# A change to a kernel

A Trainium2 kernel in raw Bass. Each change is traced through the code before it is run; then its result is given, and at the end why.

## The inputs

From the reference program:

~~~python
D_MODEL = 1024
BATCH = 1
SEQ = 256
DEPTH = 2
GRID_W = 64
CTX_LEN = 256
HEAD_DIM = 64
MLA_HEADS = D_MODEL // (2 * HEAD_DIM)
MLA_Q_RANK = 3 * D_MODEL // 8
MLA_KV_RANK = D_MODEL // 4
MLA_NOPE = HEAD_DIM
MLA_ROPE = HEAD_DIM // 2
MLA_QK = MLA_NOPE + MLA_ROPE
MLA_V = HEAD_DIM
NA_HEADS = D_MODEL // (2 * HEAD_DIM)
NA_WIN_ROWS = 8
NA_WIN_COLS = 16
D_IN = MLA_Q_RANK + MLA_KV_RANK + MLA_ROPE + 3 * NA_HEADS * HEAD_DIM
ROPE_THETA = 10000.0
Q_BLOCK = 128
CONV_WIDTH = 31
PEER_HEADS = 8
PEER_N_KEYS = 128
PEER_N_EXPERTS = PEER_N_KEYS * PEER_N_KEYS
PEER_TOPK = 16
PEER_KEY_DIM = 256
PEER_TOKEN_BLOCK = 128
EPS = 1e-6
CHUNK = 64
RMS_EPS = 1e-6
D_FF = 2816
DA_HEADS = 4
DA_HEAD_DIM = 64
DA_V_DIM = 2 * DA_HEAD_DIM
DA_WIDTH = DA_HEADS * DA_V_DIM
ML_HEADS = 4
ML_QK_DIM = 64
ML_V_DIM = 128
ML_WIDTH = ML_HEADS * ML_V_DIM
ML_CONV = 4
ML_QK_COLS = 2 * ML_HEADS * ML_QK_DIM
MIX_WIDTH = DA_WIDTH + ML_WIDTH
SPLIT_IDX = tuple(int(s) for s in np.cumsum(COLS)[:-1])
def setup_inputs(seed=0):
    out = dict(first_inputs(seed))
    for name, value in second_inputs(seed + 1).items():
        if name != "x":
            out[name + "_2"] = value
    return out
def setup_inputs(seed=0):
    import zlib
    import numpy as np
    out = dict(_drawn_inputs(seed))
    spreads = {}
    factors = {'g_norm1': 2.741,
     'mla_g_qa': 8.0,
     'mla_g_kva': 4.627,
     'mla_g_q': 8.0,
     'mla_g_k': 8.0,
     'na_g_q': 8.0,
     'na_g_k': 8.0,
     'na_rpb': 6.724,
     'conv_b_pw1': 18.234,
     'conv_b_ln': 8.297,
     'ml_conv_b_2': 7.95,
     'g_norm2': 3.027,
     'conv_b_dw': 8.0,
     'conv_g_ln': 2.979,
     'conv_b_pw2': 3.104}
    for name, (base, spread) in spreads.items():
        noise = np.random.default_rng([zlib.crc32(name.encode()), seed]).standard_normal(out[name].shape)
        drawn = base * np.exp(spread * noise) if base else spread * noise
        out[name] = jnp.asarray(drawn.astype(out[name].dtype))
    for name, factor in factors.items():
        out[name] = (out[name] * factor).astype(out[name].dtype)
    return out
~~~

## The kernel

This version passes the check below. Parts that the changes do not touch are left out, as marked.

~~~python
import itertools
import math
from collections import namedtuple
from contextlib import ExitStack
import numpy as np
import concourse.bass as bass
from concourse import mybir
F32 = mybir.dt.float32
F32R = mybir.dt.float32r
U32 = mybir.dt.uint32
ALU = mybir.AluOpType
ACT = mybir.ActivationFunctionType
AX_X = mybir.AxisListType.X
P = 128
D = 1024
KC = D // P
T = 256
TB = T // P
S2 = 2 * T
GRID_W = 64
H = 8
NOPE, ROPE = 64, 32
QK = NOPE + ROPE
# ... lines 24 to 44 left out
WORK_BANKS = [4, 5, 6]
ROW_RING, MOD_ROWS = 7, 80
KEPT = 7
KEPT_QUERIES = list(range(9, 16))
# ... lines 49 to 55 stand in the diff
WAVE_GROUPS = H // GROUP_HEADS
GROUPS = WAVES * WAVE_GROUPS
WAVE_PICKS = WAVE_GROUPS * TOPK
PICKS = GROUPS * TOPK
GLU_COLS = [slice(0, 160), slice(160, 256)]
OUT_COLS = [slice(0, 128), slice(128, 256)]
# ... lines 62 to 81 left out
ADA_PARTS = [(0, 0, 4), (0, 4, 12), (1, 0, 4), (1, 4, 12)]
ADA_TILES = 16
EARLY_ROWS = 5
# ... lines 85 to 87 left out
ALL_BANKS = [4, 5, 6, 7, 0, 1, 2, 3]
# ... lines 89 to 93 left out
AHEAD = 4
# ... lines 95 to 131 left out
        self.bank_set = STREAM_BANKS
# ... lines 133 to 177 left out
def gather_order():
    order = {"pe": {}, "act": {}, "dve": {}}
# ... lines 180 to 193 left out
    for part in range(3):
# ... lines 195 to 223 left out
        step, lag = CHAIN_STEP[b], PW2_LAG[b]
# ... lines 225 to 243 left out
        for part in range(3):
            put("choose", c, part, dve=beat + 1 + max(late - 4, 0) + 2 * part)
        put("exps", c, act=beat + 6 + max(late - 4, 0))
    for v in range(ALL_WAVES):
        if v:
            put("rows", v, pe=WAVE_PICKS * v - 12, act=WAVE_PICKS * v - 10)
        end = WAVE_PICKS * (v + 1)
# ... lines 251 to 257 left out
S0 num3 S1 sub2 S2 T0 S3 sub3 T1 O0 S4 T2 out4 S5 T3 O1 out5 S6 T4 out6 S7 T5 O2 sub0 out7 T6 T7 O3
out0 sub1 out1 out2 out3"""
MIX_ORDER = [(w.rstrip("0123456789"), int(w[len(w.rstrip("0123456789")):])) for w in MIX_ORDER.split()]
MIX_TILED = ("gate", "z", "vl", "vd", "out")
MIX_SPLIT = [(what, i) for what, i in MIX_ORDER if what in ("gate", "z", "vl", "vd")]
SPLITS = len(MIX_SPLIT)
# ... lines 264 to 278 stand in the diff
    for i in range(items + 1):
        if i < items:
            order.append(("T", i))
        if i >= pair and i % pair == 0:
            order.append(("O", i // pair - 1))
        if i + SOFTMAX_AHEAD < items:
            order.append(("S", i + SOFTMAX_AHEAD))
    return order
def make_plan():
    plan = Plan()
    out = {}
    plan.bank_set = [1, 2, 3]
    rows = plan.products(ADA_TILES // 4)
    plan.bank_set = [0]
    out["ada", 0] = rows, plan.product(Use(0, 0, 0))
    plan.bank_set = STREAM_BANKS
# ... lines 295 to 308 left out
    def hn(j):
        a["hn"][j] = [plan.product() for _ in range((2, 4, 4, 4, 4)[j])]
    a["t_kn"] = plan.tiles(4)
    a["kn"] = [plan.product(t) for t in a["t_kn"]]
    hn(0)
    plan.marks.append((plan.index, "values"))
    a["t_vn"] = plan.tiles(4)
    hn(1)
# ... lines 317 to 326 stand in the diff
    a["vm"] += [plan.product() for _ in range(2)]
    a["order"] = attention_order(32, 4)
    plan.bank_set = ALL_BANKS
    for step in a["order"]:
        a[step] = plan.product()
    plan.bank_set = STREAM_BANKS
    plan.marks.append((plan.index, "out"))
# ... lines 334 to 336 left out
    plan.bank_set = [1]
    a = {"norm": plan.product()}
    plan.bank_set = WORK_BANKS
    for beat in range(FIRST_BEAT, END_BEAT):
        for step in ORDER["pe"].get(beat, ()):
# ... lines 342 to 375 left out
    plan.bank_set = STREAM_BANKS
# ... lines 377 to 399 left out
        plan.bank_set = STREAM_BANKS
# ... lines 401 to 404 left out
def bass_two_blocks(nc, stream, ada_in, mod_rows_in, c_rows, x_cols, ctx_cols, cols_in, const_in, tab_attn, tab_mix, rpb_windows, keys_in, kept_in, gain_rows,
                    experts, out):
    plan, PL = make_plan()
    exp_scale_m = QK ** -0.5
    exp_scale_n = NOPE ** -0.5
    with ExitStack() as ctx:
        def sb(name, shape, dt=F32):
            return ctx.enter_context(nc.sbuf_tensor(name, shape, dt))
        def sem(name):
            return ctx.enter_context(nc.semaphore(name))
# ... lines 415 to 418 left out
        with nc.sbuf_tensor("held", [P, KC, D], F32) as held, nc.sbuf_tensor("gated", [P, 2, TOPK, WAVE], F32) as gated:
# ... lines 420 to 433 left out
        small = sb("small", [P, 256])
# ... lines 435 to 443 left out
        def bank(pr):
            return ps[:, pr.bank, :]
        def y_tok(b):
            return ps[:, 2 * b:2 * b + 2, :].rearrange("p b n -> p (b n)")
        def col(name, k=0, n=1, rows=slice(0, P)):
            return cols[rows, COL[name][0] + k:COL[name][0] + k + n]
        def const(name, rows=slice(0, P), a=0, b=None):
# ... lines 451 to 459 left out
        A = carve([("a2", KC * S2), ("ctx", KC * T), ("cq", 3 * T), ("ckv", 2 * S2), ("kr", S2),
                   ("qn", 4 * T), ("kn", 4 * S2), ("vn", 4 * S2), ("qm", H * T), ("km", H * S2), ("vm", 4 * S2),
                   ("tab", 2 * T + TB * T), ("nb", TB * H * T), ("oT", KC * T), ("pt", 2 * 4 * T), ("spare", D), ("krt", S2)])
        mod_flat = mod_rows[:, :, :].rearrange("p q n -> p (q n)")
        ada_first = [held[:, k, :] for k in range(KC)] + \
            [A[name][:, D * k:D * (k + 1)] for name, n in (("qm", 2), ("km", 4), ("vm", 2)) for k in range(n)]
        a2 = A["a2"].rearrange("p (c t) -> p c t", c=KC)
# ... lines 467 to 469 left out
        kr, kr_turn = A["kr"], A["krt"]
        qn = A["qn"].rearrange("p (c t) -> p c t", c=4)
        kn = A["kn"].rearrange("p (c t) -> p c t", c=4)
        vn = A["vn"].rearrange("p (b n) -> p b n", b=4)
        qm = A["qm"].rearrange("p (h t) -> p h t", h=H)
        km = A["km"].rearrange("p (h t) -> p h t", h=H)
        vm = A["vm"].rearrange("p (b n) -> p b n", b=4)
        cos_m, sin_m = A["tab"][:, 0:T], A["tab"][:, T:2 * T]
        na_mask = A["tab"][:, 2 * T:].rearrange("p (b k) -> p b k", b=TB)
        nb = A["nb"].rearrange("p (b r h k) -> p b r h k", b=TB, r=T // GRID_W, h=H)
# ... lines 480 to 486 stand in the diff
        p_turn = [A[name][:, 4 * T * e:4 * T * (e + 1)].rearrange("p (k t) -> p k t", k=4)
                  for name in ("ctx", "pt") for e in range(2)]
        R = carve([("keys", 2 * H * NKEY), ("hb", 2 * D), ("q", 2 * H * T), ("s", 2 * 2 * NKEY), ("s2", 2 * NKEY),
# ... lines 490 to 492 left out
                   ("diag", DIAGS * WAVE), ("y", HALF), ("uv", ARENA_PAIRS * 2 * D),
# ... lines 494 to 552 left out
        gained = M["z"][:, 0:TB * D].rearrange("p (b n) -> p b n", b=TB)
# ... lines 554 to 556 left out
        u_t = M["ut"].rearrange("p (b h) -> p b h", b=TB)
        ml_arg = M["arg"].rearrange("p (b s t) -> p b s t", b=2, s=TB)
        ml_e = M["e"].rearrange("p (b s t) -> p b s t", b=2, s=TB)
# ... lines 560 to 571 stand in the diff
            F_BASE[f] = FF_TILES * f
            W_BASE["ffn", f] = FF_TILES * f
        SPLIT_BASE, PART_BASE = {}, {}
# ... lines 575 to 577 left out
        A_BASE = {key: KC * place for place, key in enumerate(BLOCKS)}
# ... lines 579 to 593 left out
        consts_loaded = sem("consts_loaded")
# ... lines 595 to 597 left out
        table_loaded = sem("table_loaded")
# ... lines 599 to 604 left out
        row_landed = [sem(f"row_landed{r}") for r in range(ROW_RING)]
        row_dot = sem("row_dot")
# ... lines 607 to 617 left out
        latent_normed = sem("latent_normed")
        vn_ready = sem("vn_ready")
        kr_spread = sem("kr_spread")
        head_sq = sem("head_sq")
        head_normed = sem("head_normed")
        rope_done = sem("rope_done")
        nb_ready = sem("nb_ready")
# ... lines 625 to 687 left out
        def wait_product(eng, pr, i=0, back=0):
            sems = tile_done if pr.on_tile else bank_ready
            eng.wait_ge(sems[pr.unit], pr.ready_per * i + (pr.ready - back * pr.ready_per))
        def wait_taken(eng, pr, i=0):
            eng.wait_ge(bank_taken[pr.bank], pr.use + pr.per * i)
# ... lines 693 to 730 left out
        n_tiles = PL["end", phases[-1]]
        block = ctx.enter_context(nc.Block())
        @block.sync
        def _(sp):
# ... lines 735 to 779 left out
            for at, step in plan.marks + [(n_tiles, None)]:
# ... lines 781 to 787 left out
                elif step == "out":
                    wait_product(sp, PL["attn"]["vm"][3])
                    sp.wait_ge(row_dot, MOD_ROWS)
                    sp.dma_start(held[:, :, :], kept_in[0:KC].rearrange("m p n -> p m n")).then_inc(held_loaded, 16)
                elif step == "queries":
                    wait_product(sp, PL["attn"]["O", H - 1])
                    for i in range(KEPT):
                        keep(i, KC + i)
                else:
                    for e in range(2):
                        i = 2 * KEPT_GLU.index(step[2]) + e
                        wait_product(sp, PL["gather", 0]["query", 0, 1, KEPT_QUERIES[i]])
# ... lines 800 to 804 left out
        @block.gpsimd
        def _(pool):
            def weight_rows(first, end):
# ... lines 808 to 881 stand in the diff
                        pool.wait_ge(expert_ready, k // TOPK + 1)
                    if k >= PAIR_RING:
                        pool.wait_ge(v_used, k - PAIR_RING + 1)
                    if k == ARENA_PAIRS:
                        wait_product(pool, PL["gather", 0]["late", KC - 1])
# ... lines 887 to 897 left out
        def _(act):
            act.dma_start(h_res[:, :, :], x_cols).then_inc(x_loaded, 16)
            act.dma_start(con[:, :], const_in).then_inc(consts_loaded, 16)
            act.dma_start(cols[:, COLS_FIRST:NCOL], cols_in[:, COLS_FIRST:NCOL]).then_inc(consts_loaded, 16)
            def load_tables():
                n_rows = T // GRID_W
                act.dma_start(A["tab"], tab_attn).then_inc(table_loaded, 16)
# ... lines 905 to 910 left out
            act.activation(cond[:, :, 0], col("c", 0, KC), ACT.Silu).then_inc(cond_ready, 1)
            act.activation(cond[:, :, 1], col("c_ctx", 0, KC), ACT.Silu).then_inc(cond_ready, 1)
# ... lines 913 to 915 left out
            def ada(part):
                act.preload_act_table_set(ROOT_SET)
                act.wait_ge(consts_loaded, 32)
# ... lines 919 to 925 left out
            def square_input(src, key):
                act.activation(sq[:, :], src, ACT.Square).then_inc(squares_ready, 1)
            logs = [0]
            def inverse_root(pr, dst, n, rows=P):
                wait_product(act, pr)
                act.activation(dst, bank(pr)[0:rows, 0:dst.shape[-1]], ACT.Ln, scale=1.0 / n,
                               bias=const("eps", slice(0, rows))).then_inc(root_log, 1)
# ... lines 933 to 937 left out
            def shift(key, dst, shift_col):
                for c in range(KC):
                    act.wait_ge(scaled_ready, FEEDS[key] - KC + c + 1)
                    act.activation(dst(c), dst(c), ACT.Identity, bias=shift_col(c)).then_inc(a_ready, 1)
            def split_high_half(pl, i, o, half):
                t, _ = stream_tile(pl, i, o)
                part = slice(HALF * half, HALF * (half + 1))
                act.activation(w_hi[:, o % 2, part], weights[:, t.unit, part], ACT.Copy).then_inc(hi_ready, 1)
# ... lines 946 to 978 left out
            def mix_high_half(l, o, half):
                t = PL["mix", l]["t", MIX_SPLIT[o][0], MIX_SPLIT[o][1]]
                part = slice(HALF * half, HALF * (half + 1))
                act.activation(w_hi[:, o % 2, part], weights[:, t.unit, part], ACT.Copy).then_inc(mix_hi, 1)
# ... lines 983 to 985 left out
            def mix_high(l, o):
                mix_landed(l, o)
                for half in range(2):
                    if half and o - 2 < COLUMN_SPLITS:
                        wait_product(act, PL["mix", l][MIX_SPLIT[o - 2]])
# ... lines 991 to 998 left out
            def split_high_input(key, pl, gain_col):
                for c in range(KC):
# ... lines 1001 to 1006 left out
                    act.activation(a_hi[:, c, :], bank(pr)[:, T * i:T * (i + 1)], ACT.Copy,
                                   scale=gain_col(c)).then_inc(a_hi_ready, 1)
# ... lines 1009 to 1018 left out
            def square_chunks(key, added):
                for c in range(KC):
                    added(c)
                    act.activation(squares_of(key, c), h_res[:, c, norm_cols[key]], ACT.Square).then_inc(chunk_squared, 1)
            def square_block(key):
                part = norm_cols[key]
                act.activation(squares[:, :, 0:width(part)], h_res[:, :, part], ACT.Square).then_inc(block_squared, 1)
# ... lines 1026 to 1028 left out
            def attn():
# ... lines 1030 to 1035 left out
                shift("ctx", lambda c: a2[:, c, T:S2], lambda c: mod[:, 0, c, 1:2])
                act.preload_act_table(ACT.Silu)
                act.wait_ge(c_row_loaded, 16)
                act.activation(c_row, c_row, ACT.Silu).then_inc(c_row_ready, 1)
                act.preload_act_table_set(ROOT_SET)
                for m in range(3):
                    copy_product(pl["cq"][m], cq[:, m, :], bank(pl["cq"][m])[:, 0:T])
# ... lines 1043 to 1049 stand in the diff
                act.activation(sq[:, 3 * T:3 * T + 2 * S2], A["ckv"], ACT.Square).then_inc(latent_sq, 1)
                for m in range(4):
                    copy_product(pl["qn"][m], qn[:, m, :], bank(pl["qn"][m])[:, 0:T])
                inverse_root(pl["sum_cq"], rstd[:, 0, :], 3 * P)
                inverse_root(pl["sum_ckv"], kv_rstd, 2 * P)
                def head_square(j):
# ... lines 1056 to 1080 stand in the diff
                    act.activation(q_turn[NOPE:QK, 2 * j:2 * j + 2, :],
                                   bank(pr)[QK:P, :].rearrange("p (h t) -> p h t", h=2), ACT.Copy)
                    copy_product(pr, qm[0:QK, 2 * j:2 * j + 2, :],
                                 bank(pr)[0:QK, :].rearrange("p (h t) -> p h t", h=2))
                wait_taken(act, pl["qup"][3])
                head_square(2)
                def key_copy(h):
                    copy_product(pl["kup"][h], km[0:NOPE, h, :], bank(pl["kup"][h])[0:NOPE, :])
                def value_copies(b):
                    for block in (b, b + 1):
# ... lines 1091 to 1108 stand in the diff
                        ins = act.activation(probs[:, i % AHEAD, :], bank(pr), ACT.Exp,
                                             bias=neg_max[:, i:i + 1], accum_out=row_sum[:, i:i + 1])
                        taken(ins, pr)
                    else:
                        act.activation(probs[:, i % AHEAD, :], shifted[:, i % AHEAD, :], ACT.Exp, scale=-1.0,
                                       bias=neg_max[:, i:i + 1], accum_out=row_sum[:, i:i + 1]).then_inc(exp_ready, 1)
                for what, i in softmax_order(4 * H, 4):
                    pr = pl[what, i]
# ... lines 1117 to 1123 stand in the diff
            def gather():
                pl = PL["gather", 0]
                def pick(k):
                    at = k % PICKS
                    one = slice(at, at + 1)
# ... lines 1129 to 1172 left out
                def fold(v):
# ... lines 1174 to 1176 left out
                    act.activation(y_wave, ps[:, v % 2, :], ACT.Copy).then_inc(y_copied, 1)
# ... lines 1178 to 1186 left out
                def pw1(b, c):
# ... lines 1188 to 1198 left out
                    act.activation(t, t, ACT.Copy, scale=0.5, bias=0.5).then_inc(sig_ready, 1)
                def diags(b, c, part):
                    for j in range(part * TAP_PART, min(TAPS, (part + 1) * TAP_PART)):
# ... lines 1202 to 1208 left out
                        act.activation(tap_diags[:, k % TAP_DIAGS, :], const("ident"), ACT.Copy,
                                       scale=col("w_dw", TAPS * c + j)).then_inc(tap_diag, 1)
# ... lines 1211 to 1215 left out
                def var(b):
                    n = width(OUT_COLS[b])
                    act.wait_ge(centred, 3 * b + 1)
                    act.activation(squares[:, :, 0:n], acc[:, :, 0:n], ACT.Square).then_inc(centred, 1)
# ... lines 1220 to 1222 left out
                def spread(b):
                    act.wait_ge(centred, 3 * b + 3)
                    for c in range(KC):
                        act.activation(a_in[:, c, OUT_COLS[b]], acc[:, c, 0:width(OUT_COLS[b])], ACT.Silu,
                                       scale=col("g_ln", c), bias=col("b_ln", c)).then_inc(conv_act, 1)
# ... lines 1228 to 1245 left out
                square_chunks("first", lambda c: wait_taken(act, PL["attn"]["out"][c]))
# ... lines 1247 to 1310 left out
            def mix(l):
                pl = PL["mix", l]
                place = BLOCKS.index(("mix", l))
                act.dma_start(M["tab"], tab_mix).then_inc(table_loaded, 16)
# ... lines 1315 to 1333 left out
                def values_copy(dst, y0, last):
                    act.wait_ge(mix_used, halves_used(l, MIX_SPLIT.index(last) + 1))
                    for b in range(TB):
                        act.activation(dst[:, b, :], ps[:, y0 + b, :], ACT.Copy).then_inc(v_mix, 1)
# ... lines 1338 to 1363 left out
                act.activation(small[:, 34:36], small[:, 32:34], ACT.Exp).then_inc(lam_exp, 1)
# ... lines 1365 to 1442 left out
        def _(pe):
            def claim(pr, i=0):
                if pr.use > 1:
                    pe.wait_ge(bank_taken[pr.bank], pr.use - 1 + pr.per * i)
# ... lines 1447 to 1510 left out
            def ada(part):
# ... lines 1512 to 1514 left out
                pe.wait_ge(consts_loaded, 32)
# ... lines 1516 to 1528 left out
            def attn():
                pl = PL["attn"]
                def head_sums(j):
                    rows, src, width = heads[j][0:3]
                    pe.wait_ge(head_sq, j + 1)
# ... lines 1534 to 1537 left out
                lat = lambda k: a2[:, k, 0:T]
# ... lines 1539 to 1546 left out
                pe.wait_ge(a_ready, FEEDS["ctx"])
# ... lines 1548 to 1553 left out
                linear(t, bank(pr)[NOPE:P, :], both, b=2 * ROPE).then_inc(tile_done[t.unit], 1)
                for m, t in enumerate(pl["t_qn"]):
                    pr = pl["qn"][m]
                    claim(pr)
                    linear(t, bank(pr)[:, 0:T], lat).then_inc(tile_done[t.unit], 1)
# ... lines 1559 to 1577 left out
                pe.wait_ge(latent_normed, 2)
# ... lines 1579 to 1603 left out
                def values_up(first):
                    for b in range(first, first + 2):
                        pr = pl["vm"][b]
                        claim(pr)
                        for k, t in enumerate(pl["t_kvup"]):
                            ins = pe.matmul(bank(pr), ckv[:, k, P * b:P * (b + 1)],
# ... lines 1610 to 1634 stand in the diff
                            rows = slice(64 * (h % 2), 64 * (h % 2) + 64)
                            q, k = qn[rows, (h - H) // 2, P * qb:P * (qb + 1)], kn[rows, (h - H) // 2, :]
                        finish(pe.matmul(bank(pr), q, k, start=True, stop=True), pr)
                    elif what == "T":
                        pe.wait_ge(probs_ready, i + 1)
                        turn(pr, [(bank(pr)[:, P * k:P * (k + 1)], probs[:, i % AHEAD, P * k:P * (k + 1)], P)
# ... lines 1641 to 1652 left out
                wait_taken(pe, pl["O", H - 1])
# ... lines 1654 to 1881 left out
            def mix(l):
# ... lines 1883 to 1890 left out
                def split_columns(what, c):
                    o, pr = MIX_SPLIT.index((what, c)), pl[what, c]
                    dst = bank(pr)[:, 0:T]
# ... lines 1894 to 1936 left out
                def spread(h):
                    pr = pl["spread", h]
                    claim(pr)
                    finish(pe.matmul(bank(pr), const("sel", slice(0, ML_H), P * h, P * (h + 1)),
                                     grow[0:ML_H, 7:9, :], start=True, stop=True), pr)
# ... lines 1942 to 1962 left out
                def scores(i):
                    h, qb = i // 2, i % 2
# ... lines 1965 to 2013 left out
        def _(dve):
            order = {"n": 0, "i": None, "per": 0}
            def link(ins):
                ins.then_inc(dve_order, 1)
                order["n"] += 1
                n = order["n"]
                dve.wait_ge(dve_order, n if order["i"] is None else order["i"] * order["per"] + n)
# ... lines 2021 to 2026 left out
            dve.wait_ge(consts_loaded, 32)
# ... lines 2028 to 2035 left out
            def ada(part):
                pr = PL["ada", part][1]
                l, first, end = ADA_PARTS[part]
# ... lines 2039 to 2041 left out
                ins = dve.tensor_tensor(mod[:, l, first:first + n],
                                        bank(pr)[:, 0:2 * n].rearrange("p (m e) -> p m e", e=2), bias, ALU.add)
                taken(ins, pr)
                wait_taken(dve, pr)
                gains(part)
            def row_dots(first, end):
                if first == 0:
# ... lines 2049 to 2055 stand in the diff
            def add_bias(l, first, n):
                link(dve.tensor_tensor(mod[:, l, first:first + n, 0], mod[:, l, first:first + n, 0],
                                       col("b_ada", 48 * l + first, n), ALU.add))
            def ada_rows(part):
                l, first, end = ADA_PARTS[part]
                first, n = 4 * first, 4 * (end - first)
                dve.wait_ge(row_dot, sum(ROW_TILES[0:part]))
# ... lines 2063 to 2118 left out
            def post_rows(s):
# ... lines 2120 to 2124 left out
                for b in range(TB):
# ... lines 2126 to 2128 left out
                    dve.scalar_tensor_tensor(out=h_tok[:, b, :], in0=gained[:, b, :], scalar=row_root[:, 3, b:b + 1],
                                             in1=h_tok[:, b, :], op0=ALU.mult, op1=ALU.add).then_inc(rows_added, 1)
# ... lines 2131 to 2135 left out
            def attn():
# ... lines 2137 to 2139 left out
                apply_norm("ctx", pl["norm"][1], lambda c: ctx_t[:, c, :], lambda c: gain[:, 1, c:c + 1],
                           lambda c: a2[:, c, T:S2], scaled_ready)
                row_dots(0, 24)
                for pr, r, src, n, g in ((pl["sum_cq"], rstd[:, 0, :], cq, 3, "g_qa"),
                                         (pl["sum_ckv"], kv_rstd, ckv, 2, "g_kva")):
                    wait_taken(dve, pr)
                    for c in range(n):
                        ins = dve.scalar_tensor_tensor(out=src[:, c, :], in0=src[:, c, :], scalar=col(g, c), in1=r,
# ... lines 2148 to 2162 stand in the diff
                        wait_taken(dve, pr)
                        ins = dve.scalar_tensor_tensor(out=src[:, part], in0=src[:, part],
                                                       scalar=gain_col, in1=r, op0=ALU.mult,
# ... lines 2166 to 2186 stand in the diff
                        dve.reduce_max(neg_max[:, i:i + 1], bank(pr), AX_X, negate=True).then_inc(max_ready, 1)
                    else:
                        s = shifted[:, i % AHEAD, :]
                        by_row = lambda x: x[:, 0:T].rearrange("p (r k) -> p r k", k=GRID_W)
                        link(dve.tensor_tensor_reduce(by_row(s), by_row(bank(pr)), nb[:, qb, :, h - H, :], -1.0, HIGHEST,
                                                      ALU.add, ALU.min, raw_max[:, i:i + 1]))
                        taken(dve.tensor_tensor_reduce(s[:, T:S2].rearrange("p (b n) -> p b n", b=2),
# ... lines 2194 to 2198 left out
                def normalise(i):
                    if i < 2 * H:
                        wait_taken(dve, pl["S", i])
                    else:
                        dve.wait_ge(exp_ready, i - 2 * H + 1)
                    link(dve.reciprocal(row_sum[:, i:i + 1], row_sum[:, i:i + 1]))
                    dve.tensor_scalar(probs[:, i % AHEAD, :], probs[:, i % AHEAD, :], row_sum[:, i:i + 1], None,
                                      ALU.mult).then_inc(probs_ready, 1)
                for i in range(SOFTMAX_AHEAD):
                    row_max(i)
                for i in range(4 * H):
# ... lines 2210 to 2215 stand in the diff
                    taken(dve.scalar_tensor_tensor(out=x, in0=bank(pr)[:, 0:P], scalar=mod[:, 0, 16 + m, 0:1],
                                                   in1=x, op0=ALU.mult, op1=ALU.add), pr)
                wait_taken(dve, pl["out"][7])
            def gather():
                pl = PL["gather", 0]
# ... lines 2221 to 2240 left out
                def choose(c, part):
# ... lines 2242 to 2264 left out
                    dve.scalar_tensor_tensor(out=expert[:, TOPK * at:TOPK * (at + 1)], in0=pick[:, 0],
                                             scalar=float(NKEY), in1=pick[:, 1], op0=ALU.mult,
                                             op1=ALU.add).then_inc(expert_ready, 1)
# ... lines 2268 to 2289 left out
                def late(m):
# ... lines 2291 to 2294 left out
                    dve.scalar_tensor_tensor(out=x, in0=bank(pr)[:, P * (m % 4):P * (m % 4 + 1)],
                                             scalar=mod[:, 0, 16 + m, 0:1], in1=x, op0=ALU.mult,
                                             op1=ALU.add).then_inc(late_added, 1)
# ... lines 2298 to 2302 left out
                def late_mods(_):
                    ada_rows(2)
                    ada_rows(3)
                    dve.tensor_scalar(half_bias, col("b_pw1", 8, 8), 0.5, None, ALU.mult).then_inc(half_bias_ready, 1)
                    dve.tensor_tensor(pw2_bias, col("b_pw2", 0, 8), mod[:, 1, 16:24, 0], ALU.mult).then_inc(biases_ready, 1)
# ... lines 2308 to 2362 left out
                def spread(b):
                    n = width(OUT_COLS[b])
                    wait_taken(dve, pl["var", b])
                    part = acc[:, :, 0:n]
                    dve.tensor_tensor(part, part, rstd[:, 0, OUT_COLS[b]].unsqueeze(1).to_broadcast([P, KC, n]),
                                      ALU.mult).then_inc(centred, 1)
                def pw2(b, m):
# ... lines 2370 to 2374 left out
                    dve.tensor_tensor(x, x, tmp, ALU.add).then_inc(chunk_added, 1)
# ... lines 2376 to 2440 left out
            def mix(l):
# ... lines 2442 to 2453 left out
                dve.reduce_sum(small[:, 32:34], tmp, AX_X).then_inc(lam_sum, 1)
# ... lines 2455 to 2511 left out
                dve.tensor_scalar(g(2), g(2), 1.0, None, ALU.add).then_inc(gate_e1, 1)
# ... lines 2513 to 2519 left out
                dve.wait_ge(table_loaded, 16 * (2 + l))
# ... lines 2521 to 2556 left out
                def chunk_arguments(h):
                    pr = pl["spread", h]
                    wait_product(dve, pr)
                    dve.tensor_tensor(ml_arg[:, h % 2], bank(pr)[:, 0:T].unsqueeze(1).to_broadcast([P, TB, T]),
                                      causal, ALU.add).then_inc(ml_arg_ready, 1)
# ... lines 2562 to 2631 left out
    part = w[:, P * m:P * (m + 1)]
# ... lines 2633 to 2658 left out
    for first in (672, 1184):
# ... lines 2660 to 2771 left out
    for half in range(2):
        rows = slice(NOPE + half * ROPE // 2, NOPE + (half + 1) * ROPE // 2)
        tab_attn[rows, 0:T] = np.cos(ang)
        tab_attn[rows, T:2 * T] = (2 * half - 1) * np.sin(ang)
    first = np.clip(t % GRID_W - WIN_COLS // 2, 0, GRID_W - WIN_COLS)[:, None]
# ... lines 2777 to 2793 left out
    plan, _ = make_plan()
# ... lines 2795 to 2835 left out
~~~

## The check

Each version is built for the chip and then run in the instruction-level simulator with its race detector on. The run must end, and the outputs must be finite and agree with the reference within bounds. A version can fail by a data race, a semaphore race, a deadlock, NaN or inf, wrong values, a read of memory that it has not written, or a refusal by the build. The simulator fills memory that was never written with NaN and refuses most reads of bytes that still belong to an earlier tile.

## Change 1, to the kernel above

~~~diff
--- before.py
+++ after.py
@@ -49,7 +49,8 @@
 KEPT_AT = 23777
 KEPT_GLU = [7]
 ROW_TILES = [4 * (end - first) for _, first, end in [(0, 4, 12), (1, 0, 4), (1, 4, 12)]]
-SPREAD_AT, BIAS_AT, TURN_AT = 30, [40, 50], 66
+BIAS_AT = [30, 40, 50]
+DEFERRED_ROWS, LAST_ROWS = 74, 76
 WAVE = 32
 WAVES = T // WAVE
 GROUP_HEADS = P // WAVE
@@ -264,15 +265,22 @@
 COLUMN_SPLITS = sum(what in ("gate", "z") for what, _ in MIX_SPLIT)
 MIX_BANKS = {"gate": [0], "S": [4], "T": [6], "O": [7], "sub": [7]}
 SUB_ORDER = [2, 3, 0, 1]
+def head_block(i):
+    if i < 2 * H:
+        return i // 2, i % 2
+    return 2 * (i // 4) + i % 2, i % 4 // 2
 def attention_order(items, pair):
     order = [("S", i) for i in range(AHEAD)]
     for i in range(items + 1):
         if i < items:
             order.append(("T", i))
+        ahead = i + AHEAD
+        if ahead < 2 * H:
+            order.append(("S", ahead))
+        elif ahead < items and ahead % 2 == 0:
+            order += [("S", ahead), ("S", ahead + 1)]
         if i >= pair and i % pair == 0:
             order.append(("O", i // pair - 1))
-        if i + AHEAD < items:
-            order.append(("S", i + AHEAD))
     return order
 def softmax_order(items, pair):
     order = [("S", i) for i in range(SOFTMAX_AHEAD)]
@@ -317,10 +325,10 @@
     a["t_qup"] = plan.tiles(3)
     a["qup"] = [plan.product() for _ in range(3)] + [plan.product(a["t_qup"][2])]
     a["t_kvup"] = [Kept(KEPT + k, 1) for k in range(2)]
+    plan.bank_set = ALL_BANKS
     a["kup"] = [plan.product() for _ in range(4)]
     hn(2)
     a["kup"] += [plan.product() for _ in range(4)]
-    plan.bank_set = ALL_BANKS
     hn(3)
     a["vm"] = [plan.product() for _ in range(2)]
     hn(4)
@@ -480,7 +488,7 @@
         nb_flat = A["nb"].rearrange("p (b n) -> p b n", b=TB)
         oT = A["oT"].rearrange("p (c t) -> p c t", c=KC)
         hn_buf = [sq[:, :], sq[:, :], sq[:, :], A["a2"][:, 0:KC * T], A["a2"][:, KC * T:2 * KC * T]]
-        q_turn = A["a2"][:, KC * T:2 * KC * T].rearrange("p (h t) -> p h t", h=H)
+        q_turn = A["vm"].rearrange("p (h t) -> p h t", h=H)
         probs = A["a2"][:, 0:AHEAD * S2].rearrange("p (b k) -> p b k", b=AHEAD)
         shifted = A["a2"][:, AHEAD * S2:2 * AHEAD * S2].rearrange("p (b k) -> p b k", b=AHEAD)
         kv_rstd = A["ctx"][:, S2:2 * S2]
@@ -560,12 +568,16 @@
         ml_w = M["w"].rearrange("p (b s t) -> p b s t", b=2, s=TB)
         ml_emn = M["emn"].rearrange("p (b t) -> p b t", b=2)
         ml_den = M["den"].rearrange("p (b t) -> p b t", b=2)
-        Q_TURNED = 14
+        KEYS_TURNED, QUERIES_TURNED = 1, 2
+        rot = slice(NOPE, QK)
         heads = [(P, A["qn"], NOPE, "na_g_q"), (P, A["kn"], NOPE, "na_g_k"), (QK, A["qm"][0:QK, :], QK, "g_q"),
                  (QK, A["km"][0:QK, 0:4 * S2], QK, "g_k"), (QK, A["km"][0:QK, 4 * S2:8 * S2], QK, "g_k")]
         halves = lambda a: [a[:, 0:D], a[:, D:2 * D]]
         c_row = mod_flat[:, 0:D]
         row_ring = halves(A["oT"]) + halves(A["pt"]) + [A["spare"], mod_flat[:, D:2 * D], A["ctx"][:, D:2 * D]]
+        last_rows = [A["spare"], mod_flat[:, D:2 * D]]
+        def row_place(k):
+            return row_ring[k % ROW_RING] if k < LAST_ROWS else last_rows[(k - LAST_ROWS) % 2]
         mod_at = [(l, m) for l, first, end in ADA_PARTS[1:] for m in range(4 * first, 4 * end)]
         W_BASE, F_BASE = {}, {}
         for f in range(2 * LAYERS):
@@ -808,74 +820,26 @@
                 for k in range(first, end):
                     if k == 6:
                         pool.wait_ge(scaled_ready, FEEDS["ctx"])
-                    if k >= ROW_RING:
+                    if k >= LAST_ROWS:
+                        pool.wait_ge(row_dot, k - len(last_rows) + 1)
+                    elif k >= ROW_RING:
                         pool.wait_ge(row_dot, k - ROW_RING + 1)
-                    pool.dma_start(row_ring[k % ROW_RING], mod_rows_in[k]).then_inc(row_landed[k % ROW_RING], 16)
+                    pool.dma_start(row_place(k), mod_rows_in[k]).then_inc(row_landed[k % ROW_RING], 16)
             def attn():
-                roped = [0]
-                def rope_step(ins):
-                    ins.then_inc(rope_done, 1)
-                    roped[0] += 1
-                    pool.wait_ge(rope_done, roped[0])
-                rot = slice(NOPE, QK)
-                rope_cos, rope_sin = A["ctx"][rot, 0:T], A["ctx"][rot, T:2 * T]
-                def rope_tables(which):
-                    rope_step(pool.tensor_scalar(rope_cos, cos_m[rot], col(which, rows=rot), None, ALU.mult))
-                    rope_step(pool.tensor_scalar(rope_sin, sin_m[rot], col(which + "_turn", rows=rot), None, ALU.mult))
-                def turn_keys():
-                    x, x_turn = kr[rot, 0:T], kr_turn[rot, 0:T]
-                    rope_tables("g_k")
-                    rope_step(pool.tensor_tensor(x_turn, x_turn, rope_sin, ALU.mult))
-                    rope_step(pool.tensor_tensor(x, x, rope_cos, ALU.mult))
-                    rope_step(pool.tensor_tensor(x, x, x_turn, ALU.add))
-                    rope_step(pool.tensor_scalar(kr[rot, T:S2], kr[rot, T:S2], col("g_k", rows=rot), None, ALU.mult))
-                    rope_tables("g_q")
-                def turn_queries(h0, step):
-                    part = slice(h0, h0 + 4)
-                    x, x_turn = qm[rot, part, :], q_turn[rot, part, :]
-                    wide = lambda tab: tab.unsqueeze(1).to_broadcast([ROPE, 4, T])
-                    if step == 0:
-                        rope_step(pool.tensor_tensor(x_turn, x_turn, wide(rope_sin), ALU.mult))
-                    elif step == 1:
-                        rope_step(pool.tensor_tensor(x, x, wide(rope_cos), ALU.mult))
-                    else:
-                        rope_step(pool.tensor_tensor(x, x, x_turn, ALU.add))
-                def spread_keys(j):
-                    for c, pr in enumerate(PL["attn"]["hn"][j]):
-                        wait_taken(pool, pr)
-                        rope_step(pool.tensor_tensor(km[rot, 4 * (j - 3) + c, :], kr[rot, :],
-                                                     hn_buf[j][rot, S2 * c:S2 * (c + 1)], ALU.mult))
                 pool.wait_ge(ada_landed[ADA_TILES // 2 - 2], 32)
                 weight_rows(0, EARLY_ROWS)
                 pool.wait_ge(mod_turned, 4)
                 pool.dma_start(c_row, c_rows).then_inc(c_row_loaded, 16)
-                weight_rows(EARLY_ROWS, SPREAD_AT)
-                wait_taken(pool, PL["attn"]["kr"])
-                pool.wait_ge(consts_loaded, 32)
-                pool.tensor_copy(km[NOPE:QK, :, :], kr[NOPE:QK, :].unsqueeze(1).to_broadcast([ROPE, H, S2])) \
-                    .then_inc(kr_spread, 1)
+                weight_rows(EARLY_ROWS, BIAS_AT[0])
                 pool.wait_ge(bias_loaded, 16 * T // GRID_W)
                 pool.wait_ge(table_loaded, 16)
-                pool.wait_ge(kr_spread, 1)
                 for b in range(TB):
-                    weight_rows(SPREAD_AT if b == 0 else BIAS_AT[b - 1], BIAS_AT[b])
+                    weight_rows(BIAS_AT[b], BIAS_AT[b + 1])
                     if b:
                         pool.wait_ge(nb_ready, b)
                     mask = na_mask[:, b].rearrange("p (r k) -> p r k", k=GRID_W).unsqueeze(2)
                     pool.tensor_tensor(nb[:, b], nb[:, b], mask.to_broadcast([P, T // GRID_W, H, GRID_W]), ALU.add).then_inc(nb_ready, 1)
-                weight_rows(BIAS_AT[-1], TURN_AT)
-                pool.wait_ge(nb_ready, TB)
-                turn_keys()
-                pool.wait_ge(head_sq, 3)
-                first = TURN_AT
-                for h0 in (0, 4):
-                    for step in range(3):
-                        turn_queries(h0, step)
-                        weight_rows(first, min(first + 2, MOD_ROWS))
-                        first += 2
-                weight_rows(first, MOD_ROWS)
-                spread_keys(3)
-                spread_keys(4)
+                weight_rows(BIAS_AT[-1], MOD_ROWS)
             def gather():
                 for k in range(ALL_PICKS):
                     if k % TOPK == 0:
@@ -1043,7 +1007,7 @@
                 for m in range(2):
                     copy_product(pl["ckv"][m], ckv[:, m, :], bank(pl["ckv"][m]))
                 wait_product(act, pl["kr"])
-                act.activation(kr_turn[NOPE:QK, :], bank(pl["kr"])[QK:P, :], ACT.Copy)
+                act.activation(kr_turn[rot, 0:T], bank(pl["kr"])[QK:P, 0:T], ACT.Copy)
                 copy_product(pl["kr"], kr[NOPE:QK, :], bank(pl["kr"])[NOPE:QK, :])
                 wait_taken(act, pl["kr"])
                 act.activation(sq[:, 0:3 * T], A["cq"], ACT.Square).then_inc(latent_sq, 1)
@@ -1056,25 +1020,30 @@
                     rows, src = heads[j][0:2]
                     if j in (1, 2):
                         act.wait_ge(head_normed, j)
-                    if j == 4:
-                        act.wait_ge(rope_done, Q_TURNED)
+                    if j >= 3:
+                        rows, src = NOPE, src[0:NOPE]
                     act.activation(hn_buf[j][0:rows, 0:src.shape[-1]], src, ACT.Square).then_inc(head_sq, 1)
-                def head_root(j, between=None):
+                spread = lambda x: x[rot, :].unsqueeze(1).to_broadcast([ROPE, H // 2, S2])
+                def head_root(j, first=0, end=None):
                     rows, src, width = heads[j][0:3]
-                    for c, pr in enumerate(pl["hn"][j]):
+                    for c, pr in list(enumerate(pl["hn"][j]))[first:end]:
                         inverse_root(pr, hn_buf[j][0:rows, c * 512:(c + 1) * 512], width, rows)
-                        if between is not None:
-                            between(c)
                 head_square(0)
                 for m in range(4):
                     copy_product(pl["kn"][m], kn[:, m, :], bank(pl["kn"][m]))
                 head_root(0)
                 wait_taken(act, pl["kn"][3])
                 head_square(1)
+                act.wait_ge(rope_done, KEYS_TURNED)
+                for half in range(2):
+                    act.activation(km[rot, 4 * half:4 * half + 4, :], spread(kr_turn), ACT.Copy).then_inc(kr_spread, 1)
                 head_root(1)
                 act.wait_ge(tile_done[pl["t_vn"][3].unit], pl["t_vn"][3].first)
                 for b in range(4):
                     act.activation(vn[:, b, :], ps[:, b, :], ACT.Copy).then_inc(vn_ready, 1)
+                for half in range(2):
+                    act.activation(hn_buf[3 + half].rearrange("p (h t) -> p h t", t=S2)[rot], spread(kr), ACT.Square) \
+                        .then_inc(kr_spread, 1)
                 for j in range(4):
                     pr = pl["qup"][j]
                     wait_product(act, pr)
@@ -1091,18 +1060,24 @@
                         copy_product(pl["vm"][block], vm[:, block, :], bank(pl["vm"][block]))
                 for h in range(4):
                     key_copy(h)
-                act.wait_ge(kr_spread, 1)
                 wait_taken(act, pl["kup"][3])
                 head_square(3)
-                head_root(2, lambda c: key_copy(4 + c))
+                head_root(2, 0, 2)
+                key_copy(4)
+                head_root(2, 2, 3)
+                key_copy(5)
+                head_root(2, 3, 4)
+                key_copy(6)
+                key_copy(7)
                 wait_taken(act, pl["kup"][7])
                 head_square(4)
                 head_root(3)
+                act.wait_ge(rope_done, QUERIES_TURNED)
                 value_copies(0)
                 head_root(4)
                 value_copies(2)
                 def exps(i):
-                    h, qb = i // 2, i % 2
+                    h, qb = head_block(i)
                     pr = pl["S", i]
                     act.wait_ge(max_ready, i + 1)
                     if h < H:
@@ -1117,7 +1092,8 @@
                     if what == "S":
                         exps(i)
                     elif what == "T":
-                        dst = p_turn[i // 2 % 4][:, :, P * (i % 2):P * (i % 2 + 1)]
+                        h, qb = head_block(i)
+                        dst = p_turn[h % 4][:, :, P * qb:P * (qb + 1)]
                         copy_product(pr, dst, bank(pr).rearrange("p (k t) -> p k t", k=4))
                     else:
                         copy_product(pr, oT[:, i, :], bank(pr)[:, 0:T])
@@ -1610,25 +1586,28 @@
                                             kept[t.at].rearrange("p (h n) -> p h n", h=H)[:, :, NOPE:P],
                                             start=(k == 0), stop=(k == 1))
                         finish(ins, pr)
+                pe.wait_ge(vn_ready, 4)
                 keys_up(0)
                 head_sums(2)
                 keys_up(4)
-                pe.wait_ge(vn_ready, 4)
+                pe.wait_ge(kr_spread, 4)
                 head_sums(3)
                 values_up(0)
                 head_sums(4)
                 values_up(2)
-                pe.wait_ge(head_normed, 4)
                 for what, i in pl["order"]:
                     pr = pl[what, i]
                     if what == "S":
-                        h, qb = i // 2, i % 2
+                        h, qb = head_block(i)
                         if i == 0:
-                            pe.wait_ge(rope_done, Q_TURNED + 4)
+                            pe.wait_ge(head_normed, 4)
                         if i == H:
                             pe.wait_ge(head_normed, 5)
-                            pe.wait_ge(rope_done, Q_TURNED + 8)
-                        claim(pr)
+                        if h < H:
+                            claim(pr)
+                        elif i % 2 == 0:
+                            claim(pr)
+                            claim(pl["S", i + 1])
                         if h < H:
                             q, k = qm[0:QK, h, P * qb:P * (qb + 1)], km[0:QK, h, :]
                         else:
@@ -2049,7 +2028,7 @@
                     dve.wait_ge(c_row_ready, 1)
                 for k in range(first, end):
                     l, m = mod_at[k]
-                    tile = row_ring[k % ROW_RING]
+                    tile = row_place(k)
                     dve.wait_ge(row_landed[k % ROW_RING], 16 * (k // ROW_RING + 1))
                     dve.scalar_tensor_tensor(out=tile, in0=tile, scalar=1.0, in1=c_row, op0=ALU.mult, op1=ALU.mult,
                                              accum_out=mod[:, l, m, 0:1]).then_inc(row_dot, 1)
@@ -2148,15 +2127,15 @@
                                                        op0=ALU.mult, op1=ALU.mult)
                     ins.then_inc(latent_normed, 1)
                 rows_of = lambda n: slice(0, n)
-                q_gain = small[:, 224:226]
+                q_gain = small[:, 224:227]
                 dve.tensor_scalar(q_gain[:, 0:1], col("na_g_q"), exp_scale_n, None, ALU.mult)
-                dve.memset(q_gain[NOPE:QK, 1:2], exp_scale_m)
+                dve.memset(q_gain[rot, 1:2], exp_scale_m)
+                dve.memset(q_gain[rot, 2:3], 1.0)
+                dve.tensor_scalar(q_gain[0:NOPE, 2:3], col("g_k", rows=slice(0, NOPE)), 1.0, None, ALU.mult)
                 link(dve.tensor_scalar(q_gain[0:NOPE, 1:2], col("g_q", rows=slice(0, NOPE)), exp_scale_m, None, ALU.mult))
                 def head_apply(j):
                     rows, src, width, g = heads[j]
-                    if j >= 3:
-                        rows, src = NOPE, src[0:NOPE]
-                    gain_col = q_gain[rows_of(rows), j // 2:j // 2 + 1] if j in (0, 2) else col(g, rows=rows_of(rows))
+                    gain_col = col(g) if j == 1 else q_gain[rows_of(rows), (j + 1) // 2:(j + 1) // 2 + 1]
                     for pr_c, pr in enumerate(pl["hn"][j]):
                         part = slice(512 * pr_c, 512 * (pr_c + 1))
                         r = hn_buf[j][0:rows, part]
@@ -2166,21 +2145,44 @@
                                                        op1=ALU.mult)
                     ins.then_inc(head_normed, 1)
                     dve.wait_ge(head_normed, j + 1)
+                def turn_keys():
+                    lat, spare = kr_turn[rot, 0:T], kr_turn[rot, T:S2]
+                    wait_taken(dve, pl["kr"])
+                    dve.wait_ge(table_loaded, 16)
+                    dve.scalar_tensor_tensor(out=lat, in0=lat, scalar=col("g_k_turn", rows=rot), in1=sin_m[rot],
+                                             op0=ALU.mult, op1=ALU.mult)
+                    link(dve.scalar_tensor_tensor(out=spare, in0=kr[rot, 0:T], scalar=col("g_k", rows=rot), in1=cos_m[rot],
+                                                  op0=ALU.mult, op1=ALU.mult))
+                    link(dve.tensor_tensor(lat, lat, spare, ALU.add))
+                    dve.tensor_scalar(spare, kr[rot, T:S2], col("g_k", rows=rot), None, ALU.mult).then_inc(rope_done, 1)
+                def turn_queries():
+                    wide = lambda tab: tab[rot].unsqueeze(1).to_broadcast([ROPE, H, T])
+                    x, x_turn = qm[rot], q_turn[rot]
+                    wait_taken(dve, pl["qup"][3])
+                    dve.scalar_tensor_tensor(out=x_turn, in0=x_turn, scalar=col("g_q_turn", rows=rot), in1=wide(sin_m),
+                                             op0=ALU.mult, op1=ALU.mult)
+                    dve.wait_ge(head_sq, 3)
+                    link(dve.scalar_tensor_tensor(out=x, in0=x, scalar=col("g_q", rows=rot), in1=wide(cos_m),
+                                                  op0=ALU.mult, op1=ALU.mult))
+                    dve.tensor_tensor(x, x, x_turn, ALU.add).then_inc(rope_done, 1)
+                    dve.wait_ge(rope_done, QUERIES_TURNED)
+                turn_keys()
                 row_dots(24, 38)
                 head_apply(0)
                 row_dots(38, 46)
                 head_apply(1)
                 ada_rows(1)
-                row_dots(46, 74)
-                dve.wait_ge(rope_done, Q_TURNED)
+                row_dots(46, 62)
+                turn_queries()
+                row_dots(62, 67)
                 head_apply(2)
-                row_dots(74, 77)
+                row_dots(67, 70)
                 head_apply(3)
-                row_dots(77, MOD_ROWS)
+                row_dots(70, DEFERRED_ROWS)
                 head_apply(4)
                 dve.wait_ge(nb_ready, TB)
                 def row_max(i):
-                    h, qb = i // 2, i % 2
+                    h, qb = head_block(i)
                     pr = pl["S", i]
                     wait_product(dve, pr)
                     if h < H:
@@ -2210,6 +2212,8 @@
                     normalise(i)
                     if i + SOFTMAX_AHEAD < 4 * H:
                         row_max(i + SOFTMAX_AHEAD)
+                    if i % 2 and i // 2 < MOD_ROWS - DEFERRED_ROWS:
+                        row_dots(DEFERRED_ROWS + i // 2, DEFERRED_ROWS + i // 2 + 1)
                 for m, pr in enumerate(pl["out"]):
                     wait_product(dve, pr)
                     x = h_res[:, m, block_cols[0]]
~~~

### Trace

1. Hunks in order.
- Constants: `SPREAD_AT`, `TURN_AT` go; `BIAS_AT` becomes [30, 40, 50]; `DEFERRED_ROWS`=74, `LAST_ROWS`=76.
- `head_block`, `attention_order`: new item-to-head map from item 16; S issued in pairs, before O.
- Plan: `ALL_BANKS` starts at `kup`.
- `q_turn` moves from `a2` to `vm`.
- `rot`, `last_rows`, `row_place` are new.
- Pool: all rope work and key spreading removed.
- ACT: half of `kr_turn`, spreading into `km`, squares of `kr`, interleaved `head_root(2)`, a wait before `value_copies(0)`.
- PE: `vn_ready`, `kr_spread`, `head_normed` waits; paired claims.
- DVE: `q_gain` gets a third column, `turn_keys`, `turn_queries`, deferred row dots.

2. Row buffers. Does a row land on live bytes? Rows 70 to 73 use residues 0 to 3 (`oT`, `pt`) and are consumed by `row_dots(70, DEFERRED_ROWS)` before `head_apply(4)`. Row 74 has residue 4 (`spare`), 75 has 5 (`mod_flat[:, D:2*D]`). Row 76 takes `spare` after `row_dot >= 75`, thus after row 74 was consumed; 77 takes `mod_flat` after 76; 78 and 79 wait for 77 and 78. None of 74 to 79 touches `oT`, `pt` or `ctx`, which softmax needs. `c_row` is the other half of `mod_flat` and survives.

3. Row semaphores. Row 76 increments `row_landed[6]`; earlier rows 6, 13, ..., 69 are ten, so it makes 176, and the wait is 16*(76//7+1)=176. Row 79: residue 2, 16*12=192, rows 2..79 are twelve. The counts agree. Dots occur at i=1,3,...,11 for rows 74..79, so `row_dot` reaches 80 and the `held` load's wait on `MOD_ROWS` is met during softmax. `ada_rows(1)` needs 32 rows, done by 46.

4. `turn_keys`. ACT writes `kr_turn[rot, 0:T]`, then `kr`, whose copy gives `bank_taken`; DVE has `wait_taken(dve, pl["kr"])` and `table_loaded` 16. `lat` is kr_turn*g_turn*sin, `spare` is kr*g*cos, linked, then summed and linked; `spare` is then overwritten by the context half and `rope_done` becomes 1. Is `lat` stale at the add? The link waits on the next instruction, issued after it on the in-order Vector queue. The Trainium skill's VectorE page says a semaphore or one intervening op removes stale reads; here there are both. All operands start at partition 64, so the quadrants match. Every column of `kr_turn[rot]` is written before ACT spreads it.

5. Key spread. ACT waits `rope_done` 1 and copies `kr_turn` to `km[rot]` in two halves, then squares raw `kr` into `hn_buf[3]` and `[4]`, reaching `kr_spread` 4. These buffers are `a2`; could PE still read it? `act.wait_ge(tile_done[pl["t_vn"][3].unit], ...)` precedes, and the later up-projections read latents. `head_square(3)` fills rows 0:64, the squares fill 64:96, and PE waits both before `head_sums(3)`. The squared values are unrotated, as the old code squared unrotated spread keys. DVE never writes `kr` now. `head_apply(3)` multiplies all 96 rows by the root: gain index (3+1)//2=2, with `g_k` on 0:64 and 1.0 on `rot`, where gain is already in. j=4 gives 2, j=2 gives 1, j=0 gives 0. Correct.

6. `q_turn` in `vm`: H*T=2048=4*S2, it fits. ACT writes it before each `qup` copy; DVE waits `qup[3]` taken. `vm` is overwritten only after `rope_done` 2. DVE rotates `qm` only after `head_sq` 3, so the squares read raw values. The add follows a linked op; `rope_done` 2 is awaited before `head_apply(2)`. Shapes are [32, 8, 256], tables broadcast through a zero step, all from partition 64.
The third gain column `small[:, 226]` could collide with another use of `small`; its map is left out, so nothing is settled there.

7. Cyclic wait in the head phase? DVE reaches `turn_keys` after the latent norms, whose roots ACT issues earlier than its `rope_done` wait. `turn_queries` needs `head_sq` 3, which needs `head_normed` 2 from `head_apply(1)`, earlier on DVE. ACT's wait for 2 follows `head_root(3)`; DVE needs for it only rows up to 62, supplied by Pool, whose bias step waits on loads and its own `nb_ready`. No cycle.

8. Banks of `kup`. Banks 0 to 3 held `vn`, read by ACT; PE now has `pe.wait_ge(vn_ready, 4)` before `keys_up(0)`. If the eight banks rotate: in the order kup0-3, hn2, kup4-7, hn3, vm0-1, hn4, vm2-3 each product from kup4 on reclaims the one eight earlier. hn3[3] needs hn2[3], which ACT drains before `key_copy(6)`; PE has issued kup4-7 already. vm0-1 need kup4-5; hn4 needs kup6-7 and hn3[0-1], all drained before `value_copies(0)`. It progresses.

9. Attention order. S0..S3 lead; i=0..11 give S4..S15; i=12 gives S16 and S17, i=13 none, i=26 gives S30 and S31. All 32 appear once. Items 16..19 map to (8,0), (9,0), (8,1), (9,1), and 31 to (15,1); each O still covers two heads over four items, and `p_turn[h % 4]` matches. For T8 the slot of head 0 is reused after PE passed O0, issued at i=4.
Claims: with eight rotating banks S17 reuses T9's, S19 reuses S15's, S20 reuses S17's, S25 reuses O3's. S20 comes after T16; `row_max(17)` needs at most item 16 normalised, so no cycle. S16/S17 lie in distinct banks, so adjacent row tiles (0:64 and 64:128) do not share one. The odd item's omitted claim was made with the even one.

10. Wait coverage for S. i=0 waits `head_normed` 4, covering queries and keys of heads 0-3; i=8 is head 4 and waits 5. `probs` and `shifted` alias `hn_buf[3]` and `[4]`, but ACT exps follow `max_ready`, issued after `head_apply(4)`. `nb_ready` is still awaited by DVE. Pool's dropped waits guarded only its removed rope work.

11. Weighing. No fault is established. The riskiest new access is writing squares of `kr` into `a2`, closed by the `tile_done` wait on `t_vn[3]`; next is the reuse of `vm`, closed by `act.wait_ge(rope_done, QUERIES_TURNED)`. The residual risk is the unseen map of `small` and the bank allocator. The forecast is a pass.

Verdict before the run: it passes the check (chance of passing: 80 in 100).

### Result

The version passed the check. It also gave the right result on a Trainium2 chip.

## Why change 1 passed

A near version failed with a semaphore race:

~~~text
SemaphoreRace: DVE (I-18643) waits for semaphore $152 row_landed0 >= 176, which can be met by Pool (I-400) (incremented it to 176) and also by Pool (I-414) (incremented it to 192): on hardware the wait may pass after either.
~~~

From that version to this one:

~~~diff
--- before.py
+++ after.py
@@ -51,5 +51,5 @@
 ROW_TILES = [4 * (end - first) for _, first, end in [(0, 4, 12), (1, 0, 4), (1, 4, 12)]]
 BIAS_AT = [30, 40, 50]
-DEFERRED_ROWS, LAST_ROWS = 74, 77
+DEFERRED_ROWS, LAST_ROWS = 74, 76
 WAVE = 32
 WAVES = T // WAVE
@@ -576,7 +576,7 @@
         c_row = mod_flat[:, 0:D]
         row_ring = halves(A["oT"]) + halves(A["pt"]) + [A["spare"], mod_flat[:, D:2 * D], A["ctx"][:, D:2 * D]]
-        last_rows = [A["ctx"][:, 0:D], A["spare"], mod_flat[:, D:2 * D]]
+        last_rows = [A["spare"], mod_flat[:, D:2 * D]]
         def row_place(k):
-            return row_ring[k % ROW_RING] if k < LAST_ROWS else last_rows[k - LAST_ROWS]
+            return row_ring[k % ROW_RING] if k < LAST_ROWS else last_rows[(k - LAST_ROWS) % 2]
         mod_at = [(l, m) for l, first, end in ADA_PARTS[1:] for m in range(4 * first, 4 * end)]
         W_BASE, F_BASE = {}, {}
@@ -821,8 +821,6 @@
                     if k == 6:
                         pool.wait_ge(scaled_ready, FEEDS["ctx"])
-                    if k == LAST_ROWS:
-                        pool.wait_ge(latent_normed, 2)
-                    elif k > LAST_ROWS:
-                        pool.wait_ge(row_dot, k - len(last_rows) - 1 + 1)
+                    if k >= LAST_ROWS:
+                        pool.wait_ge(row_dot, k - len(last_rows) + 1)
                     elif k >= ROW_RING:
                         pool.wait_ge(row_dot, k - ROW_RING + 1)
~~~

The tightest place is the tail of the row ring, where `row_landed[k % ROW_RING]` is shared by rows seven apart. A wait of `16 * (k // ROW_RING + 1)` is sound only if the next row's increment on that semaphore is ordered after that wait or after the increments that it counts.

Here row 76 waits for `row_dot` 75 and every later row for `k - len(last_rows) + 1`, that is `k - 1`. Row 77 (`row_landed[0]`, reaching 192) needs `row_dot` 76. The dot of row 70, which waits for `row_landed[0]` at 176, is counted well before that.

In the near version row 77 was `k == LAST_ROWS` and itself waited only for `latent_normed` 2, set before dots 24 onward; row 76, ahead of it on Pool, waited for `row_dot` 70, which the dots of rows 0 to 69 meet without row 70's. Its DMA could therefore start while row 70's wait was still open. The message says just this: the wait for 176 can be met by the increment to 176 or by the one to 192.

The rule comes from the message. The DMA page supports it: two DMAs in flight on one semaphore can fill each other's count, so the wait may pass before the earlier data has fully landed. Buffers need the same line: row 76 re-enters `spare` only after row 74's dot.

The trace in hindsight. Steps 2 and 3 decided it. Step 2 gives the `row_dot` bound for rows 76 to 79, and step 3 the counts: eleven increments make 176 for row 76, twelve make 192 for row 79. Neither step asked whether a later row could meet an earlier row's wait; the bound in step 2 closes that too, though it was used only for buffers. Step 10's "Pool's dropped waits guarded only its removed rope work" holds if the removed key spreading is counted with the rope work: `pool.wait_ge(consts_loaded, 32)` and `pool.wait_ge(kr_spread, 1)` also stood ahead of the bias addition, but that reads neither result. Step 8 rests on "If the eight banks rotate", and step 9's reuse claims on the same guess; step 6 left `small` open. The pass settles those doubts for the simulator and the chip run for the result.

To carry over. When a ring of landing semaphores gets a special tail, check for each tail row that its issue waits until the earlier row on the same semaphore has landed or been consumed, apart from checking that its buffer is free.
